# A change to a kernel

A Trainium2 kernel in Tile for eight cores. Each change is traced through the code before it is run; then its result is given, and at the end why.

## The inputs

From the reference program:

~~~python
D_MODEL = 1024
BATCH = 1
SEQ = 512
DEPTH = 1
EPS = 1e-6
GLA_HEADS = 4
GLA_DK = 64
GLA_DV = 128
GLA_GATE_RANK = 16
GLA_TAU = 16.0
GLA_CHUNK = 64
DSA_HEADS = 8
DSA_Q_RANK = 256
DSA_KV_RANK = 128
DSA_HEAD_DIM = 64
DSA_V_DIM = 64
IDX_HEADS = 8
IDX_DIM = 32
DSA_TOPK_MAX = 256
Q_BLOCK = 128
MLSTM_HEADS = 4
MLSTM_DQK = 64
MLSTM_DV = 128
MLSTM_CONV = 4
MLSTM_CHUNK = 64
N_EXPERTS = 64
TOP_K = 6
N_GROUPS = 8
TOPK_GROUPS = 4
EXPERT_FF = 256
SHARED_FF = 256
ROUTED_SCALE = 2.5
TOKEN_BLOCK = 128
GLA_QK = GLA_HEADS * GLA_DK
GLA_V = GLA_HEADS * GLA_DV
DSA_V = DSA_HEADS * DSA_V_DIM
MLSTM_QK = MLSTM_HEADS * MLSTM_DQK
MLSTM_V = MLSTM_HEADS * MLSTM_DV
IN_SIZES = (GLA_QK, GLA_QK, GLA_V, GLA_V, GLA_GATE_RANK,
            DSA_Q_RANK, DSA_KV_RANK, IDX_DIM, IDX_HEADS,
            MLSTM_QK, MLSTM_QK, MLSTM_V, MLSTM_HEADS, MLSTM_HEADS, MLSTM_V,
            3 * D_MODEL)
N_IN = sum(IN_SIZES)
kernel_name = 'hybrid_gla_dsa_mlstm_moe'
~~~

The reference program's inputs, by name, type and shape, before any split over the cores:

~~~text
x: bfloat16 [1, 512, 1024]
c: bfloat16 [1, 1024]
ada_w: bfloat16 [1, 1024, 6144]
ada_b: bfloat16 [1, 6144]
norm_mix: bfloat16 [1, 1024]
norm_ffn: bfloat16 [1, 1024]
w_in: bfloat16 [1, 1024, 6592]
gla_w_a2: bfloat16 [1, 16, 256]
gla_b_a: bfloat16 [1, 256]
gla_norm: bfloat16 [1, 512]
dsa_norm_q: bfloat16 [1, 256]
dsa_norm_kv: bfloat16 [1, 128]
dsa_w_uq: bfloat16 [1, 256, 8, 64]
dsa_w_uk: bfloat16 [1, 128, 8, 64]
dsa_w_uv: bfloat16 [1, 128, 8, 64]
dsa_w_qi: bfloat16 [1, 256, 8, 32]
mlstm_conv: bfloat16 [1, 4, 512]
mlstm_b_i: bfloat16 [1, 4]
mlstm_b_f: bfloat16 [1, 4]
mlstm_norm: bfloat16 [1, 512]
w_up_a: bfloat16 [1, 512, 1024]
w_up_b: bfloat16 [1, 512, 1024]
w_up_c: bfloat16 [1, 512, 1024]
w_o: bfloat16 [1, 1024, 1024]
router_w: bfloat16 [1, 1024, 64]
router_bias: bfloat16 [1, 64]
exp_w_gate: bfloat16 [1, 64, 1024, 256]
exp_w_up: bfloat16 [1, 64, 1024, 256]
exp_w_down: bfloat16 [1, 64, 256, 1024]
sh_w_gate: bfloat16 [1, 1024, 256]
sh_w_up: bfloat16 [1, 1024, 256]
sh_w_down: bfloat16 [1, 256, 1024]
norm_final: bfloat16 [1024]
~~~

## The kernel

This version passes the check below. Parts that the changes do not touch are left out, as marked.

~~~python
import ml_dtypes
import numpy as np
import concourse.bass as bass
import concourse.tile as tile
from concourse import mybir
F32 = mybir.dt.float32
BF = mybir.dt.bfloat16
F16 = mybir.dt.float16
I32 = mybir.dt.int32
ALU = mybir.AluOpType
ACT = mybir.ActivationFunctionType
AX = mybir.AxisListType
GROUPS = [list(range(8))]
NEG = -1.0e30
EPS = 1e-6
_DBG = None
def input_shard_spec():
    all8 = ("core_a", "core_b", "hbm")
    return {
        "ada_w": (None, None, all8),
        "ada_b": (None, all8),
    }
# ... lines 23 to 60 left out
def _core_table():
# ... lines 62 to 65 left out
    for r in range(8):
# ... lines 67 to 73 left out
        R = np.arange(8)
# ... lines 75 to 86 left out
        rows.append(np.concatenate(parts, axis=1))
    return np.stack(rows).astype(np.float32), off, np.stack(poss)
def kernel(tc, ins, outs):
    nc = tc.nc
    V, S, G, T = nc.vector, nc.scalar, nc.gpsimd, nc.tensor
    Q = nc.sync
# ... lines 93 to 99 left out
    for s_ in range(2):
# ... lines 101 to 116 left out
    h2d = nc.dram_tensor("h2d", [512, 1024], BF)
    pid = nc.sync.partition_id()
    def W(name):
        return ins[name]
    from contextlib import ExitStack
    outer = ExitStack()
    with outer:
        P = outer.enter_context(tc.tile_pool(name="persist", bufs=1))
        PS = outer.enter_context(tc.tile_pool(name="psum", bufs=2, space=bass.MemoryType.PSUM))
        PJ = outer.enter_context(tc.tile_pool(name="psumj", bufs=2, space=bass.MemoryType.PSUM))
        PD = outer.enter_context(tc.tile_pool(name="psumd", bufs=4, space=bass.MemoryType.PSUM))
        def ps(dt=F32):
            n = 512 if dt == F32 else 1024
            return PS.tile([128, n], dt, tag="ps", name="ps")
        def pj2(dt=F32):
            return PJ.tile([128, 512], dt, tag="pj", name="pj")
        def pq4(dt=F32):
            n = 512 if dt == F32 else 1024
            return PD.tile([128, n], dt, tag="pd", name="pd")
        def dbg(name, ap):
            if _DBG is not None:
                _DBG(nc, name, ap)
        wst_stack = ExitStack()
        WS = outer.enter_context(tc.tile_pool(name="wstream", bufs=4))
        L_ = outer.enter_context(tc.tile_pool(name="late", bufs=1))
        M_ = wst_stack.enter_context(tc.tile_pool(name="mixer", bufs=1))
        SC = wst_stack.enter_context(tc.tile_pool(name="scratch", bufs=4))
        def scr(shape, dt, name):
            return SC.tile(shape, dt, tag="s2k", name=name)
        def allgather(*pairs):
            with tc.collective(replica_groups=GROUPS, shared_outs=[d for d, _ in pairs], sems=1) as c:
                (recv,) = c.sems
                inc = 0
                for d, s_ in pairs:
                    inc += c.remote_dma_broadcast_einops(d, s_, remote_sem=recv, repeat="R p f -> S p R f")
                c.wait_inc(recv, inc, acquire=[d for d, _ in pairs])
        def alltoall(dst, src_, pat):
            with tc.collective(replica_groups=GROUPS, shared_outs=[dst], sems=1) as c:
                (recv,) = c.sems
                inc = c.remote_dma_broadcast_einops(dst, src_, remote_sem=recv, rearrange=pat)
                c.wait_inc(recv, inc, acquire=[dst])
        ms = ExitStack()
        ET = mybir.EngineType
        ms.enter_context(tc.manual_schedule(engines={ET.PE, ET.Activation, ET.DVE, ET.SP, ET.Pool}))
        rows1 = M_.tile([22, 128], BF, name="rows1")
        identb = P.tile([128, 128], BF, name="identb")
        xn = M_.tile([67, 1024], BF, name="xn")
# ... lines 164 to 170 left out
        def adachunk(i):
            t_ = WS.tile([128, 8, 520], BF, tag="w", name="adaw")
            Q.dma_start(t_[:, :, 0:384], W("ada_w")[0].rearrange("(k p) n -> p k n", p=128)[:, :, i * 384:i * 384 + 384])
            adaw.append(t_)
# ... lines 175 to 178 left out
        def wchunk(c0, c1, after=None):
            t_ = WS.tile([128, 8, 520], BF, tag="w", name="wch")
            if after is not None:
                S.copy(t_[0:1, 0, 0:1], after)
            Q.dma_start(t_[:, :, 0:c1 - c0], win[:, :, c0:c1])
            return t_
        w0 = wchunk(1552, 1976)
        rows = M_.tile([29, 128], BF, name="rows")
# ... lines 187 to 196 left out
        NR = n
        wsm = M_.tile([128, 8, 24], BF, name="wsm")
        wqi = M_.tile([128, 2, 256], BF, name="wqi", tag="wq")
        wa2 = M_.tile([16, 256], BF, name="wa2")
        bif = M_.tile([4, 2], BF, name="bif")
        convw = M_.tile([16, 128], BF, name="convw")
# ... lines 203 to 206 left out
        ctab = P.tile([128, ctab_np.shape[1]], F32, name="ctab")
        ptab = P.tile([128, ptab_np.shape[2]], F32, name="ptab")
        wuk = M_.tile([128, 512], BF, name="wuk")
        wuq = M_.tile([128, 2, 512], BF, name="wuq")
        wuv = M_.tile([128, 512], BF, name="wuv")
        fhb = M_.tile([128, 2, 128], BF, name="fhb")
        posb = M_.tile([2, 512], BF, name="posb")
        slb = M_.tile([2, 4, 128], BF, name="slb")
        def cc_(k):
            o, w = coff[k]
            return ctab[:, o:o + w]
        def pc_(k):
            o, w = poff[k]
            return ptab[:, o:o + w]
        ident = cc_("ident")
        onest = P.tile([128, 128], F32, name="onest")
        G.memset(onest[:], 1.0)
        ones = onest[:]
        z = M_.tile([128, 3, 64], F32, name="z")
        G.memset(z[:, 2, :], 0.0)
        STM = M_.tile([128, 260], F32, name="STM")
        G.memset(STM[:, 258:260], 0.0)
        E = M_.tile([128, 7, 2, 64], F32, name="E")
        G.memset(E[:, 0, :, :], 0.0)
        identh = P.tile([128, 128], F16, name="identh")
        G.tensor_copy(identh[:], identb[:])
        FILL = {}
        def fl(key, t_, c0=0):
            with nc.named_scope("fl." + key):
                for _ in range(FILL.get(key, 0)):
                    T.matmul(t_[:, c0:c0 + 128], identb[:], identb[:], start=True, stop=True)
        def rsqrt(pool, name, src_, w, parts=128, scale=None, eps=EPS):
            va = pool.tile([parts, w], F32, name=name + "_var")
            r = pool.tile([parts, w], F32, name=name + "_r")
            t_ = pool.tile([parts, w], F32, name=name + "_t")
# ... lines 242 to 253 left out
        ssq = M_.tile([67, 1], F32, name="ssq")
        pvt = ps(BF)
        T.transpose(pvt[:, 0:22], rows1[:], identb[0:22, 0:22])
        vec1 = P.tile([128, 22], F32, name="vec1")
        V.tensor_copy(vec1[:], pvt[:, 0:22])
        cst = M_.tile([128, 8], F32, name="cst")
# ... lines 260 to 262 left out
        chl = M_.tile([128, 8, 2], BF, name="chl")
# ... lines 264 to 273 left out
        mod_own = M_.tile([128, 6], F32, name="mod_own")
# ... lines 275 to 281 left out
        mod = P.tile([128, 8, 6], F32, name="mod")
# ... lines 283 to 286 left out
        dg = M_.tile([67, 2, 67], BF, name="dg")
# ... lines 288 to 290 left out
        def pxs(k):
            return pxr[k // 4][:, (k % 4) * 67:(k % 4) * 67 + 67]
# ... lines 293 to 298 left out
        wqd = M_.tile([128, 2, 8, 4, 32], BF, name="wqd", tag="a4")
        A1 = P.tile([128, 8], F32, name="A1")
        V.scalar_tensor_tensor(A1[:], sc1, 1.0, vec1[:, 14:22], op0=ALU.add, op1=ALU.mult)
        h = M_.tile([128, 8, 67], F32, name="h")
        HL = M_.tile([128, 8, 2, 64], BF, name="HL", tag="hl2")
        HH = M_.tile([128, 8, 2, 3], BF, name="HH")
# ... lines 305 to 315 left out
        vec = P.tile([128, 64], F32, name="vec")
# ... lines 317 to 319 left out
        def vv(k):
            o, c = roff[k]
            return vec[:, o:o + c]
        def accT(dst, lhs):
            for k in range(8):
                for hl in range(2):
                    T.matmul(dst, lhs(k), HL[:, k, hl, :], start=(k == 0 and hl == 0), stop=(k == 7 and hl == 1))
        def projA(wt, offs):
            pp = pj2()
            for i, o in enumerate(offs):
                accT(pp[:, i * 64:i * 64 + 64], lambda k, o=o: wt[:, k, o:o + 128])
            return pp
        def projF(wt):
            pp = pj2()
            for i in range(4):
                for k in range(8):
                    T.matmul(pp[:, i * 64:i * 64 + 64], wt[:, k, i * 128:i * 128 + 128], hh16[:, k, :], start=(k == 0), stop=(k == 7))
            return pp
        def projN(dst, wt):
            pp = pj2()
            for k in range(8):
                T.matmul(pp[:], HL[:, k, :, :].rearrange("p a t -> p (a t)"), wt[:, k, 0:512], start=(k == 0), stop=(k == 7))
            lo_ = scr([64, 512], F32, "projlo")
            S.copy(dst, pp[0:64, :])
            S.copy(lo_[:], pp[64:128, :])
            G.tensor_tensor(dst, dst, lo_[:], op=ALU.add)
        def v4(ap):
            return ap.rearrange("p (a t) -> p a t", t=64)
# ... lines 348 to 350 left out
        KKb = M_.tile([128, 64], BF, name="KKb")
# ... lines 352 to 354 left out
        KX = M_.tile([128, 8, 64], BF, name="KX")
# ... lines 356 to 359 left out
        c3h = M_.tile([128, 3, 64], BF, name="c3h")
        c3l = M_.tile([128, 3, 64], BF, name="c3l")
# ... lines 362 to 376 left out
        Qb = M_.tile([128, 512], BF, name="Qb", tag="q1")
        S.copy(Qb[:], pqi[:])
        V.tensor_tensor(Qb[64:128, :], pqi[64:128, :], Qb[64:128, :], op=ALU.subtract)
        wix = M_.tile([128, 4], F32, name="wix")
# ... lines 381 to 386 left out
        ckr = M_.tile([128, 64], F32, name="ckr")
# ... lines 388 to 390 left out
        sq3 = M_.tile([128, 3, 64], F32, name="sq3")
# ... lines 392 to 396 left out
        iacc = M_.tile([128, 512], F32, name="iacc", tag="f2")
        def idx(g):
            pi_ = pq4()
            if g == 0:
                fl("idx0", pi_)
            T.matmul(pi_[:], Qb[:, g * 128:g * 128 + 128], kxv, start=True, stop=True)
            RG = scr([128, 512], F32, "RG")
            S.activation(RG[:], pi_[:], ACT.Relu)
            if g:
                V.scalar_tensor_tensor(iacc[:], RG[:], wix[:, g:g + 1], iacc[:], op0=ALU.mult, op1=ALU.add)
            else:
                V.tensor_scalar(iacc[:], RG[:], wix[:, g:g + 1], None, op0=ALU.mult)
# ... lines 409 to 420 left out
        Iw = M_.tile([128, 256], F32, name="Iw")
# ... lines 422 to 425 left out
        cmm = M_.tile([128, 256], F32, name="cmm")
        G.tensor_scalar(cmm[:], pc_("cmask"), NEG, None, op0=ALU.add)
        ckv = M_.tile([128, 64], F32, name="ckv")
        KVH = M_.tile([128, 8, 64], BF, name="KVH")
        KVL = M_.tile([128, 8, 64], BF, name="KVL")
        rowp = M_.tile([4, 8, 64], F32, name="rowp")
        la = M_.tile([128, 3, 64], F32, name="la")
        lt = M_.tile([128, 3, 64], F32, name="lt")
        cum = M_.tile([128, 3, 64], F32, name="cum")
        dk = M_.tile([128, 2, 64], F32, name="dk")
        qdec = M_.tile([128, 2, 64], F32, name="qdec")
        hh16 = M_.tile([128, 8, 64], F16, name="hh16")
        STG = M_.tile([128, 258], F32, name="STG")
        cg = cum[:, 0:2, :]
        o = {}
        def g_kv():
            o["rqk"] = rqk = M_.tile([128, 128], F32, name="rqk")
            qva = M_.tile([128, 128], F32, name="qva")
            qt = M_.tile([128, 128], F32, name="qt")
# ... lines 445 to 459 left out
        def g_log():
            alrhl = M_.tile([16, 2, 64], BF, name="alrhl")
# ... lines 462 to 492 left out
        def g_topk():
            AB = M_.tile([128, 128], F32, name="AB")
            Iz = M_.tile([128, 256], F32, name="Iz")
# ... lines 496 to 502 left out
            Bt = M_.tile([128, 128], F32, name="Bt")
            V.tensor_copy(Bt[0:64, :], AB[64:128, :])
            V.tensor_copy(Bt[64:128, :], AB[0:64, :])
            mn = M_.tile([128, 136], F32, name="mn")
# ... lines 507 to 509 left out
            thr = M_.tile([128, 4], F32, name="thr")
# ... lines 511 to 514 left out
            cnt = M_.tile([128, 2], F32, name="cnt")
# ... lines 516 to 526 left out
            o["mneg"] = M_.tile([128, 256], BF, name="mneg", tag="q1")
# ... lines 528 to 530 left out
        def g_lat():
# ... lines 532 to 534 left out
            wukT = M_.tile([128, 4, 128], BF, name="wukT", tag="uk")
# ... lines 536 to 543 left out
            qhl = M_.tile([128, 4, 2, 2, 64], BF, name="qhl")
# ... lines 545 to 555 left out
            o["qlh"] = M_.tile([128, 512], BF, name="qlh", tag="wq")
            o["qll"] = M_.tile([128, 512], BF, name="qll")
# ... lines 558 to 562 left out
            o["ckn"] = ckn = M_.tile([128, 2, 4, 128], BF, name="ckn")
# ... lines 564 to 569 left out
        def g_att():
            ckh = KVH[:].rearrange("p r t -> p (r t)")
            ckl = KVL[:].rearrange("p r t -> p (r t)")
            pTs = M_.tile([128, 4, 512], F16, name="pTs", tag="a4")
            sx = M_.tile([128, 4, 4], F32, name="sx")
# ... lines 575 to 591 left out
            for g in range(4):
                pl = pls[g]
                V.tensor_reduce(sx[:, g, 0:1], pl[:], axis=AX.X, op=ALU.max, negate=True)
                pb = M_.tile([128, 512], F16, name="pb", bufs=4)
# ... lines 596 to 621 left out
            olh = M_.tile([128, 512], BF, name="olh", tag="uk")
            oll = M_.tile([128, 512], BF, name="oll")
# ... lines 624 to 632 left out
            o["obhl"] = obhl = M_.tile([128, 4, 2, 64], BF, name="obhl")
# ... lines 634 to 640 left out
        def g_proj():
            cw = M_.tile([128, 4, 4], F32, name="cw")
            pcw = PJ.tile([128, 1024], BF, tag="pj", name="pcw")
# ... lines 644 to 652 left out
            craw = M_.tile([128, 4, 67], F32, name="craw")
            S.copy(craw[:, :, 3:67], v4(pcr[:, 0:256]))
            S.activation(craw[:, :, 0:3], pcr[:, 256:268].rearrange("p (a t) -> p a t", t=3), ACT.Copy, scale=pc_("halo"))
            conv = M_.tile([128, 4, 64], F32, name="conv")
            ctmp = M_.tile([128, 4, 64], F32, name="ctmp")
# ... lines 658 to 669 left out
            o["vc"] = M_.tile([64, 512], F32, name="vc")
# ... lines 671 to 676 left out
            o["qs"] = M_.tile([128, 2, 64], F32, name="qs")
            o["ka"] = M_.tile([128, 2, 64], F32, name="kaT")
# ... lines 679 to 684 left out
            o["va"] = M_.tile([64, 512], F32, name="va")
# ... lines 686 to 688 left out
            gn = M_.tile([128, 8], F32, name="gn")
            S.activation(gn[:], vec[:, roff["gla_norm"][0]:roff["gla_norm"][0] + 8], ACT.Copy, scale=0.5)
            o["gga"] = gga = M_.tile([128, 4, 64], F32, name="gga")
            o["ggc"] = ggc = M_.tile([128, 4, 64], F32, name="ggc")
            gaS = M_.tile([128, 4, 64], F32, name="gaS")
# ... lines 694 to 702 left out
            o["gat"] = gat = M_.tile([128, 24, 64], F32, name="gat")
            for c in range(6):
# ... lines 705 to 708 left out
                else:
                    nm = ("w_up_c", "w_up_a", "w_up_b")[c - 3]
                    t_ = WS.tile([128, 4, 1024], BF, tag="w", name=nm)
# ... lines 712 to 718 left out
                yield
        def state_mm(dst, kn, vsrc, key):
            for i in range(2):
                p_ = ps()
                fl(key + str(i), p_)
                T.matmul(p_[:, 0:256], kn[:, i, :], vsrc[:, i * 256:i * 256 + 256], start=True, stop=True)
                for j in range(2):
                    S.copy(dst[64 * j:64 * j + 64, i * 128:i * 128 + 128], p_[64 * j:64 * j + 64, j * 128:j * 128 + 128])
        def g_ml():
# ... lines 728 to 731 left out
            o["aw"] = aw = M_.tile([64, 2, 4], F32, name="aw")
            S.copy(aw[:], pa[0:64, 0:8].rearrange("p (a b) -> p a b", b=4))
            yield
            qkc = M_.tile([128, 4, 64], F32, name="qkc")
# ... lines 736 to 739 left out
            o["qcm"] = qcm = M_.tile([128, 2, 2, 64], F32, name="qcm")
# ... lines 741 to 747 left out
            kws = M_.tile([64, 4, 64], F32, name="kws")
# ... lines 749 to 757 left out
            o["STMA"] = STMA = M_.tile([128, 8, 260], F32, name="STMA", tag="stma")
            allgather((STMA[:], STM[:]))
            yield
        def g_gla():
            G.tensor_tensor(dk[:], dk[:], o["ka"][:], op=ALU.mult)
            yield
            kdn = M_.tile([64, 2, 128], F32, name="kdn")
# ... lines 765 to 771 left out
            o["STGA"] = STGA = M_.tile([128, 8, 258], F32, name="STGA")
            allgather((STGA[:], STG[:]))
            yield
        def g_glai():
# ... lines 776 to 786 left out
            KE = M_.tile([128, 7, 2, 64], F32, name="KE")
            EM = M_.tile([128, 7, 2, 64], F32, name="EM")
            o["qdm"] = qdm = M_.tile([128, 2, 2, 64], F32, name="qdm")
# ... lines 790 to 798 left out
            o["PG"] = PG = M_.tile([64, 4, 64], F32, name="PG")
# ... lines 800 to 811 left out
        SS = None
        nst = M_.tile([128, 2], F32, name="nst")
        wM = M_.tile([128, 2, 8], F32, name="wM")
        wG = M_.tile([128, 2, 8], F32, name="wG")
        def g_cml():
            STMA = o["STMA"]
            tri = pc_("tri").rearrange("p (a b) -> p a b", b=8)
            mt = M_.tile([4, 8, 8], F32, name="mt")
            mr = M_.tile([4, 40], F32, name="mr")
# ... lines 821 to 834 left out
            o["rexp"] = rexp = M_.tile([4, 3, 4, 64], F32, name="rexp")
# ... lines 836 to 845 left out
            o["SS"] = SS = M_.tile([128, 2, 2, 128], F32, name="SS", tag="f2")
            nt = M_.tile([128, 2, 8], F32, name="nt")
            V.tensor_tensor(nt[:], wM[:], STMA[:, :, 256:258].rearrange("p r a -> p a r"), op=ALU.mult)
            V.tensor_reduce(nst[:], nt[:], axis=AX.X, op=ALU.add)
            pd_ = M_.tile([128, 7, 2, 128], F32, name="pd1", tag="pd")
# ... lines 851 to 855 left out
        def g_cgl():
            STGA = o["STGA"]
            SS = o["SS"]
            tri = pc_("tri").rearrange("p (a b) -> p a b", b=8)
            tg = M_.tile([128, 2, 8, 8], F32, name="tg")
# ... lines 861 to 866 left out
            pd_ = M_.tile([128, 7, 2, 128], F32, name="pd0", tag="pd")
# ... lines 868 to 872 left out
        def head_out(key, name, pnum, gg, add_den):
            sqn = M_.tile([128, 256], F32, name=name + "_sq")
# ... lines 875 to 883 left out
            else:
                dsum = M_.tile([128, 2], F32, name=name + "_ds")
                V.tensor_tensor(dsum[:], pst[:, 0:2], add_den, op=ALU.add)
                r = rsqrt(M_, name, dsum[:], 2, eps=1e-37)
            dgr = M_.tile([128, 2, 128], F32, name=name + "_dg")
# ... lines 889 to 895 left out
            tt_ = M_.tile([128, 256], F32, name=name + "_tt")
            V.tensor_tensor(tt_[:], pR[:, 0:256], gg[:].rearrange("p a t -> p (a t)"), op=ALU.mult)
            V.tensor_tensor(tt_[:], tt_[:], pnum[:, 0:256], op=ALU.mult)
            o[key] = hl_ = M_.tile([128, 4, 2, 64], BF, name=name + "_hl")
# ... lines 900 to 903 left out
        def g_mout():
# ... lines 905 to 910 left out
            Wm = M_.tile([64, 4, 64], F32, name="Wm")
# ... lines 912 to 924 left out
            enm = M_.tile([128, 2], F32, name="enm")
            S.activation(enm[:], psc[:, 256:258], ACT.Exp)
            qcw = M_.tile([128, 256], F32, name="qcw")
            V.tensor_tensor(qcw[:], qcm[:].rearrange("p i j t -> p (i j t)"), wie[:], op=ALU.mult)
            PM = M_.tile([64, 4, 64], F32, name="PM")
# ... lines 930 to 942 left out
            dn = M_.tile([128, 2], F32, name="dn")
# ... lines 944 to 948 left out
        def g_gout():
            po = pq4()
            fl("o1", po)
            va, PG, SS, qdm = o["va"], o["PG"], o["SS"], o["qdm"]
            for hh in range(4):
                T.matmul(po[:, hh * 64:hh * 64 + 64], va[:, hh * 128:hh * 128 + 128], PG[:, hh, :], start=True, stop=False)
                T.matmul(po[:, hh * 64:hh * 64 + 64], SS[:, 0, hh // 2, :], qdm[:, hh // 2, hh % 2, :], start=False, stop=True)
            yield
            yield from head_out("oahl", "oar", po, o["gga"], None)
        mix = M_.tile([128, 8, 64], F32, name="mix")
        def g_up():
            for bi, (nm, key, gsec) in enumerate((("w_up_c", "ochl", 2), ("w_up_a", "oahl", 0))):
                wt = o[nm]
                hl_ = o[key]
                for hf in range(2):
# ... lines 964 to 975 left out
                    if bi:
                        V.tensor_tensor(mix[:, sl_, :], mix[:, sl_, :], dst, op=ALU.add)
                    yield
        xT = P.tile([128, 8, 64], F32, name="xT")
        g1h = P.tile([128, 8], F32, name="g1h")
        A2 = P.tile([128, 8], F32, name="A2")
        def g_misc():
            pxt = ps()
            for k in range(8):
                T.matmul(pxt[:, k * 64:k * 64 + 64], xn[0:64, k * 128:k * 128 + 128], identb[0:64, 0:64], start=True, stop=True)
            S.copy(xT[:], v4(pxt[:]))
            G.tensor_scalar(g1h[:], g1, 0.5, None, op0=ALU.mult)
            G.tensor_scalar(A2[:], sc2, 1.0, None, op0=ALU.add)
            G.tensor_tensor(A2[:], A2[:], vv("norm_ffn"), op=ALU.mult)
            yield
        gens = dict(T=g_topk(), Z=g_log(), K=g_kv(), L=g_lat(), A=g_att(), P=g_proj(), M=g_ml(), G=g_gla(), I=g_glai(),
                    m=g_cml(), g=g_cgl(), O=g_mout(), o=g_gout(), U=g_up(), X=g_misc())
        def emit(seq):
            for ch in seq.split():
                nrep = 1
                if ch[0].isdigit():
                    nrep, ch = int(ch[:-1]), ch[-1]
                for _ in range(nrep):
                    next(gens[ch])
        emit("K Z T T Z T T T P T T L Z T T P Z T M I T T M P I L G T P M L T M T G T A T G T P m A A P A A A I P A m I A g m g A O I g O A I P P I O o O O o O o P P o O P X o U U U U")
        wos = []
        for hf in range(2):
            wo = WS.tile([128, 8, 512], BF, tag="w", name="wo")
            Q.dma_start(wo[:], W("w_o")[0].rearrange("(k p) n -> p k n", p=128)[:, :, hf * 512:hf * 512 + 512])
            wos.append(wo)
        rw = L_.tile([128, 8, 64], BF, name="rw")
        Q.dma_start(rw[:], W("router_w")[0].rearrange("(k p) n -> p k n", p=128))
        rbb = L_.tile([64, 64], BF, name="rbb")
        Q.dma_start(rbb[:], W("router_bias")[0:1, :].broadcast_to([64, 64]))
        mt = L_.tile([128, 28], F32, name="mt")
# ... lines 1011 to 1014 left out
        def mine(src_, i):
            return src_[bass.ds(pid, 1), i, :, :, :].rearrange("o p k n -> p (o k) n")
        ews = []
        for i in range(2):
            t_ = WS.tile([128, 8, 520], BF, tag="w", name="ewt")
            Q.dma_start(t_[:, :, 0:256], mine(wgs, i))
            Q.dma_start(t_[:, :, 256:512], mine(wus, i))
            ews.append(t_)
        shgu = WS.tile([128, 8, 520], BF, tag="w", name="shgu")
        wt, obhl, gat = o["w_up_b"], o["obhl"], o["gat"]
        mixhl = M_.tile([128, 8, 2, 64], BF, name="mixhl", tag="hl2")
        for hf in range(2):
# ... lines 1027 to 1038 left out
            S.copy(mixhl[:, sl_, 0, :], mix[:, sl_, :])
            V.tensor_tensor(mixhl[:, sl_, 1, :], mix[:, sl_, :], mixhl[:, sl_, 0, :], op=ALU.subtract)
        x2 = P.tile([128, 8, 64], F32, name="x2")
        sq2 = scr([128, 8, 64], F32, "sq2")
# ... lines 1043 to 1045 left out
        for hf in range(2):
            pu = pq4()
            fl("wo%d" % hf, pu)
            pus.append(pu)
            for i in range(4):
                for k in range(8):
# ... lines 1052 to 1054 left out
        for hf in range(2):
# ... lines 1056 to 1064 left out
            V.tensor_tensor(xa[:, sl_, :], x2[:, sl_, :], A2[:, sl_].unsqueeze(2).to_broadcast([128, 4, 64]), op=ALU.mult)
        dbg("x2", x2[:].rearrange("p a b -> p (a b)"))
        r2 = rsqrt(M_, "r2", pr2[:, 0:64], 64, 128, 1.0 / 1024)
        h2h = P.tile([128, 8, 64], BF, name="h2h")
        h2l = L_.tile([128, 8, 64], BF, name="h2l")
        for hf in range(2):
            sl_ = slice(4 * hf, 4 * hf + 4)
            V.tensor_tensor(xa[:, sl_, :], xa[:, sl_, :], r2[:].unsqueeze(1).to_broadcast([128, 4, 64]), op=ALU.mult)
            for k in range(4 * hf, 4 * hf + 4):
                if hf == 0:
                    S.activation(h2h[:, k, :], xa[:, k, :], ACT.Identity, bias=sh2[:, k:k + 1])
                else:
                    V.tensor_scalar(h2h[:, k, :], xa[:, k, :], sh2[:, k:k + 1], None, op0=ALU.add)
        H2 = P.tile([128, 8, 8, 64], BF, name="H2")
        gsend = P.tile([128, 64], BF, name="gsend")
        ghi = P.tile([128, 64], BF, name="ghi")
        GT = P.tile([128, 8, 64], BF, name="GT")
# ... lines 1082 to 1085 left out
        hts_ = WS.tile([128, 8, 520], BF, tag="w", name="hts")
# ... lines 1087 to 1090 left out
        H2f = H2[:].rearrange("p r k t -> p r (k t)")
        moe_x = ExitStack()
        cc1 = moe_x.enter_context(tc.collective(replica_groups=GROUPS, shared_outs=[H2f, h2d[:], GT[:]], sems=3))
        if True:
            sem1, sem2, sem3 = cc1.sems
            inc1 = cc1.remote_dma_broadcast_einops(H2f, h2h[:].rearrange("p k t -> p (k t)"), remote_sem=sem1, repeat="R p f -> S p R f")
            inc2 = cc1.remote_dma_broadcast_einops(h2d[:].rearrange("(r t) (a b) -> r t a b", t=64, a=2), hts, remote_sem=sem2,
                                                 repeat="R t a b -> S R t a b")
            cc1.wait_inc(sem1, inc1, acquire=[H2f])
            cc1.wait_inc(sem2, inc2, acquire=[h2d[:]])
        for k in range(8):
            V.scalar_tensor_tensor(h2l[:, k, :], xa[:, k, :], sh2[:, k:k + 1], h2h[:, k, :], op0=ALU.add, op1=ALU.subtract)
        wst_stack.close()
        x_stack = ExitStack()
        X2 = x_stack.enter_context(tc.tile_pool(name="moe", bufs=1, reuse_waits="tile"))
        b_stack = ExitStack()
        X = b_stack.enter_context(tc.tile_pool(name="blocks", bufs=1, reuse_waits="tile"))
        EW = X.tile([128, 6, 8, 512], BF, name="EW")
        WD = X.tile([128, 6, 2, 1024], BF, name="WD")
        def ewload(i):
            Q.dma_start(EW[:, i, :, 0:256], mine(wgs, i + 2))
            Q.dma_start(EW[:, i, :, 256:512], mine(wus, i + 2))
        ewload(0)
        V.tensor_copy(EW[0:1, 1, 0, 0:1], h2l[0:1, 7, 0:1])
        QG = X.tile([7, 2, 512], F16, name="QG")
# ... lines 1116 to 1121 left out
        sc_ = L_.tile([64, 64], F32, name="sc_")
        S.activation(sc_[:], prt[0:64, 0:64], ACT.Exp, scale=-1.0)
        V.tensor_scalar(sc_[:], sc_[:], 1.0, None, op0=ALU.add)
        V.reciprocal(sc_[:], sc_[:])
        sel = L_.tile([64, 64], F32, name="sel")
        V.tensor_tensor(sel[:], sc_[:], rbb[:], op=ALU.add)
        g8 = L_.tile([64, 8, 8], F32, name="g8")
        for g in range(8):
            V.max(g8[:, g, :], sel[:, 8 * g:8 * g + 8])
        gsc = L_.tile([64, 24], F32, name="gsc")
# ... lines 1132 to 1137 left out
        t8 = L_.tile([64, 16], F32, name="t8")
        V.max(t8[:, 0:8], sel[:])
        gtd = L_.tile([64, 2, 64], F32, name="gtd")
        gts = gtd[:, 0, :]
        V.scalar_tensor_tensor(gts, sel[:], t8[:, 5:6], sc_[:], op0=ALU.is_ge, op1=ALU.mult, accum_out=t8[:, 8:9])
        V.reciprocal(t8[:, 9:10], t8[:, 8:9])
        V.tensor_scalar(gts, gts, t8[:, 9:10], 2.5, op0=ALU.mult, op1=ALU.mult)
        dbg("gts", gts)
        V.tensor_copy(gtd[:, 1, :], gts)
        def gate_exchange():
            pgt = ps()
            T.transpose(pgt[:, 0:64], gtd[:].rearrange("p a e -> p (a e)"), ident[0:64, 0:64])
            V.tensor_copy(ghi[:], pgt[:, 0:64])
            V.tensor_copy(gsend[0:64, :], ghi[0:64, :])
            V.tensor_tensor(gsend[64:128, :], pgt[64:128, 0:64], ghi[64:128, :], op=ALU.subtract)
            inc3 = cc1.remote_dma_broadcast_einops(GT[:], gsend[:], remote_sem=sem3, repeat="R p f -> S p R f")
            cc1.wait_inc(sem3, inc3, acquire=[GT[:]])
            moe_x.close()
        def more():
            S.copy(EW[0:1, 2, 0, 0:1], gsend[0:1, 0:1])
            for i in range(2, 6):
                ewload(i)
        def wload(i, b):
            G.tensor_copy(WD[0:1, i, 0, 0:1], idis[b][0:1, 0:1])
            Q.dma_start(WD[:, i, :, :], mine(wds, i + 2))
        def late():
# ... lines 1164 to 1166 left out
            shd_ = WS.tile([128, 8, 520], BF, tag="w", name="shd")
            wdd_ = WS.tile([128, 8, 520], BF, tag="w", name="wdd")
# ... lines 1169 to 1172 left out
            for i in range(2):
                for f in range(2):
                    Q.dma_start(wdd[:, i, f, :, :], W("exp_w_down")[0].rearrange("(i c) (k p) (h n) -> c i p k h n", c=8, p=128, h=2)
                                [bass.ds(pid, 1), i, :, f, :, :].rearrange("o p h n -> p (o h) n"))
            return shd, wdd
        AT = X2.tile([128, 2, 2, 512], BF, name="AT")
        sgs = {}
        WARM = {"h": 4}
        def warm(key, t_):
            for _ in range(WARM.get(key, 0)):
                T.matmul(t_[:], identb[:], H2[:, :, 0, :], start=True, stop=True)
        def ffn(e, f, part, *mid, at=3, later=False):
# ... lines 1185 to 1188 left out
            for k in range(8):
                T.matmul(pg[:], wt_[:, k, 256 * part + f * 128:256 * part + f * 128 + 128], H2[:, :, k, :], start=(k == 0), stop=(k == 7))
                if k == at:
                    for m in mid:
                        m()
            if part == 0:
                sg = X.tile([128, 512], F32, name="sg", tag="sg", bufs=4)
                S.activation(sg[:], pg[:], ACT.Silu)
                sgs[e, f] = sg
            else:
                def times():
                    V.tensor_tensor(sgs[e, f][:], sgs[e, f][:], pg[:], op=ALU.mult)
                if later:
                    return times
                times()
        selb = X.tile([128, 2, 128], BF, name="selb")
        G.tensor_copy(selb[:], pc_("selE")[:, 0:2].unsqueeze(2).to_broadcast([128, 2, 128]))
        selS = X.tile([128, 6], BF, name="selS")
        G.tensor_copy(selS[:], pc_("selE")[:, 2:8])
        def gating(e):
            pgb = ps()
            T.matmul(pgb[:], selb[:, e, :], GTf, start=True, stop=True)
            for f in range(2):
                V.tensor_tensor(AT[:, e, f, :], sgs.pop((e, f))[:], pgb[:], op=ALU.mult)
        msk = X.tile([6, 512], F32, name="msk")
        cum = X.tile([6, 512], F32, name="cum")
        sm = X.tile([6, 16], F32, name="sm")
        eq = X.tile([6, 8], F32, name="eq")
        eqh = X.tile([6, 8], F16, name="eqh")
        eqb = X.tile([7, 8, 128], F16, name="eqb")
        G.memset(eqb[:].rearrange("p b s -> p (b s)"), 1.0)
        ei = X.tile([1, 9], I32, name="ei")
        GI = X2.tile([128, 8, 512], BF, name="GI")
        YB = X2.tile([128, 8, 1024], BF, name="YB")
        nblk, base = sm[:, 4:5], sm[:, 5:6]
        def count():
            pgo = ps()
            T.matmul(pgo[0:6, :], selS[:], GTf, start=True, stop=True)
            V.tensor_single_scalar(msk[:], pgo[0:6, :], 0.0, op=ALU.is_gt)
            S.copy(QG[0:6, 1, :], pgo[0:6, :])
            V.tensor_tensor_scan(cum[:], msk[:], msk[:], 0.0, op0=ALU.add, op1=ALU.max)
            V.tensor_scalar(sm[:, 0:4], mt[0:6, 16:20], cum[:, 511:512], None, op0=ALU.is_lt)
            V.tensor_reduce(nblk, sm[:, 0:4], axis=AX.X, op=ALU.add)
        def place():
            pb = ps()
            T.matmul(pb[0:6, 0:1], mt[0:6, 20:26], nblk, start=True, stop=True)
            V.tensor_copy(base, pb[0:6, 0:1])
            V.tensor_scalar(sm[:, 6:7], base, 128.0, None, op0=ALU.mult)
            V.scalar_tensor_tensor(QG[0:6, 0, :], cum[:], sm[:, 6:7], msk[:], op0=ALU.add, op1=ALU.mult)
            V.tensor_tensor(sm[:, 7:8], base, nblk, op=ALU.add)
            V.tensor_scalar(sm[:, 8:16], mt[0:6, 8:16], base, None, op0=ALU.is_ge)
            V.scalar_tensor_tensor(eq[:], mt[0:6, 8:16], sm[:, 7:8], sm[:, 8:16], op0=ALU.is_lt, op1=ALU.mult)
            V.tensor_copy(eqb[0:6, :, :], eq[:].unsqueeze(2).to_broadcast([6, 8, 128]))
        def which():
            pe = ps()
            T.matmul(pe[0:1, 0:8], mt[0:6, 26:27], eq[:], start=True, stop=True)
            T.matmul(pe[0:1, 8:9], mt[0:6, 27:28], nblk, start=True, stop=True)
            V.tensor_copy(ei[:], pe[0:1, 0:9])
        xb2 = X2.tile([128, 8, 64], F32, name="xb2")
        def shared():
            psh = ps()
            for m in range(4):
                for k in range(8):
                    T.matmul(psh[:, m * 64:m * 64 + 64], shgu[:, k, m * 128:m * 128 + 128], h2h[:, k, :],
                             start=(k == 0), stop=(k == 7))
            shs = X.tile([128, 128], F32, name="shs")
            S.activation(shs[:], psh[:, 0:128], ACT.Silu)
            sha = X.tile([128, 2, 64], BF, name="sha")
            V.tensor_tensor(sha[:].rearrange("p a t -> p (a t)"), shs[:], psh[:, 128:256], op=ALU.mult)
            return sha
        def shared2(sha):
            psd = ps()
            for m in range(8):
                for k in range(2):
                    T.matmul(psd[:, m * 64:m * 64 + 64], shd[:, k, m // 4, (m % 4) * 128:(m % 4) * 128 + 128], sha[:, k, :], start=(k == 0), stop=(k == 1))
            for m in range(8):
                V.scalar_tensor_tensor(xb2[:, m, :], psd[:, m * 64:m * 64 + 64], g2[:, m:m + 1], x2[:, m, :], op0=ALU.mult, op1=ALU.add)
        xgs = {}
        idis = {}
        def spread(b):
# ... lines 1269 to 1273 left out
            junk = X.tile([128, 512], F32, name="junk", tag="junk", bufs=1)
            val = X.tile([128, 2], F32, name="val", tag="val", bufs=4)
            idi = X.tile([128, 1], I32, name="idi", tag="idi", bufs=8)
            sbc = X.tile([128, 512], F16, name="sbc", tag="sbc", bufs=3)
# ... lines 1278 to 1281 left out
            xg = X.tile([128, 1024], BF, name="xg", tag="xg", bufs=8)
# ... lines 1283 to 1287 left out
        WHY = "position of one of the six experts, a sum over a one-hot column"
        def stA(b):
            pxs_ = [PJ.tile([128, 1024], BF, tag="pj", name="pxt") for _ in range(2)]
            xg = xgs.pop(b)
            for k in range(8):
                T.transpose(pxs_[k // 4][:, (k % 4) * 128:(k % 4) * 128 + 128], xg[:, k * 128:k * 128 + 128], identb[:])
            xa_ = X.tile([128, 512], BF, name="xta", tag="xta", bufs=2)
            xb_ = X.tile([128, 512], BF, name="xtb", tag="xtb", bufs=2)
            S.copy(xa_[:], pxs_[0][:, 0:512])
            V.tensor_copy(xb_[:], pxs_[1][:, 0:512])
            st["x", b] = xa_, xb_
        def load(b):
            st["e", b] = nc.values_load(ei[0:1, b:b + 1], engines=[ET.PE], min_val=0, max_val=5, skip_runtime_bounds_check_because=WHY)
        def stB(b):
            if b:
                load(b)
            e = st["e", b]
            xt = st.pop(("x", b))
            pa = pq4()
            warm("b%d" % b, pa)
            for k in range(8):
                T.matmul(pa[:], xt[k // 4][:, (k % 4) * 128:(k % 4) * 128 + 128], EW[:, bass.ds(e, 1), k, :].rearrange("p o n -> p (o n)"),
                         start=(k == 0), stop=(k == 7))
            act(b, pa, None)
        def act(b, pa, gate):
            sg = X.tile([128, 256], F32, name="sgb", tag="sgb", bufs=2)
            S.activation(sg[:], pa[:, 0:256], ACT.Silu)
            ab = X.tile([128, 256], BF, name="ab", tag="ab", bufs=2)
            if gate is None:
                V.tensor_tensor(ab[:], sg[:], pa[:, 256:512], op=ALU.mult)
            else:
                V.scalar_tensor_tensor(ab[:], sg[:], gate, pa[:, 256:512], op0=ALU.mult, op1=ALU.mult)
            st["a", b] = ab
        def stC(b):
            ab = st.pop(("a", b))
            pt = ps(BF)
            for f in range(2):
                T.transpose(pt[:, f * 128:f * 128 + 128], ab[:, f * 128:f * 128 + 128], identb[:])
            at = X.tile([128, 256], BF, name="at", tag="at", bufs=2)
            V.tensor_copy(at[:], pt[:, 0:256])
            st["t", b] = at
        def stD(b):
            at = st.pop(("t", b))
            e = st.pop(("e", b))
            for hf in range(2):
# ... lines 1333 to 1339 left out
                if hf:
                    V.tensor_copy(YB[:, b, 512:1024], py[:])
                else:
                    S.copy(YB[:, b, 0:512], py[:])
        def crowded():
            gtk = X.tile([128, 4, 6], F32, name="gtk")
# ... lines 1346 to 1351 left out
            with tc.For_i(0, 4, 1) as j:
                pys = [pj2(), pj2()]
                xt = X.tile([128, 1024], BF, name="xt", tag="xg", bufs=8)
                V.tensor_copy(xt[:].rearrange("p (k r t) -> p k r t", k=8, r=2),
                              H2[:, bass.ds(j * 2, 2), :, :].rearrange("p r k t -> p k r t"))
                gj = X.tile([128, 6], F32, name="gj")
                V.tensor_copy(gj[:], gtk[:, bass.ds(j, 1), :].rearrange("p o e -> p (o e)"))
                for hf in range(2):
                    T.matmul(pys[hf][:], GI[:, 7, 0:128], H2[:, :, 0, :], start=True, stop=False)
                with tc.For_i(0, 6, 1) as e:
                    pa = pq4()
                    for k in range(8):
# ... lines 1364 to 1388 left out
        wload(0, 0)
        ffn(1, 1, 0, lambda: spread(1))
        wload(1, 1)
        wload(2, 1)
        ffn(1, 1, 1, lambda: spread(2), lambda: load(0))
        wload(3, 2)
        wload(4, 2)
# ... lines 1396 to 1422 left out
        nb = nc.values_load(ei[0:1, 8:9], engines=[ET.PE, ET.Activation, ET.DVE, ET.Pool, ET.SP], min_val=0, max_val=24,
                            skip_runtime_bounds_check_because="six experts of at most four blocks each")
        with tc.If(nb > 8):
            crowded()
        b_stack.close()
        X = x_stack.enter_context(tc.tile_pool(name="tail", bufs=1, reuse_waits="tile"))
        nfd = X.tile([128, 8, 128], F32, name="nfd")
        for m in range(8):
            G.tensor_scalar(nfd[:, m, :], ident, vv("norm_final")[:, m:m + 1], None, op0=ALU.mult)
        on = X.tile([64, 1024], BF, name="on")
        OA = [X.tile([64, 8, 512], BF, name="OA%d" % i) for i in range(2)]
        yt = X.tile([128, 8, 64], F32, name="yt")
        ysq = X.tile([128, 8, 64], F32, name="ysq")
        pss = pj2()
        pts = [PJ.tile([128, 512], F32, tag="pj", name="ptr")]
        epst = X.tile([64, 1], F32, name="epst")
        V.memset(epst[:], EPS)
        r3 = X.tile([64, 1], F32, name="r3")
        S.activation(r3[:], epst[:], ACT.Sqrt)
        pieces = [(0, 2), (2, 4), (4, 6), (6, 7), (7, 8)]
        YRs = []
        def down(a, b, mid=None):
            Y = X.tile([128, b - a, 512], BF, name="Y", tag="Y%d" % (b - a), bufs=2)
            for d in range(a, b):
                py = pq4()
                for e in range(2):
                    for f in range(2):
                        T.matmul(py[:], wdd[:, e, f, d // 4, (d % 4) * 128:(d % 4) * 128 + 128], AT[:, e, f, :],
                                 start=(e == 0 and f == 0), stop=False)
                if mid and d == a:
                    mid()
                for b_ in range(8):
                    T.matmul(py[:], YB[:, b_, d * 128:d * 128 + 128], GI[:, b_, :], start=False, stop=(b_ == 7))
                S.copy(Y[:, d - a, :], py[:])
            YR = X.tile([128, 8, b - a, 64], BF, name="YR", tag="YR%d" % (b - a), bufs=2)
            alltoall(YR[:], Y[:].rearrange("p a (s t) -> p a s t", t=64), "R p a S t -> S p R a t")
            YRs.append(YR)
        def reduce_a(i):
            a, b = pieces[i]
            n_ = (b - a) * 64
            pr = ps()
            for r in range(8):
                T.matmul(pr[:, 0:n_], identb[:], YRs[i][:, r, :, :].rearrange("p a t -> p (a t)"), start=(r == 0), stop=(r == 7))
            for d in range(a, b):
                V.scalar_tensor_tensor(yt[:, d, :], pr[:, (d - a) * 64:(d - a) * 64 + 64], g2[:, d:d + 1], xb2[:, d, :],
                                       op0=ALU.mult, op1=ALU.add)
            S.activation(ysq[:, a:b, :], yt[:, a:b, :], ACT.Square)
        def reduce_b(i):
            a, b = pieces[i]
            for d in range(a, b):
                if d == 4:
                    pts.append(pq4())
                T.matmul(pts[d // 4][0:64, (d % 4) * 128:(d % 4) * 128 + 128], yt[:, d, :], nfd[:, d, :], start=True, stop=True)
            for d in range(a, b):
                T.matmul(pss[0:64, 0:1], ysq[:, d, :], ones[:, 0:1], start=(d == 0), stop=(d == 7))
        np_ = len(pieces)
        for i, (a, b) in enumerate(pieces):
            down(a, b, (lambda i=i: reduce_b(i - 2)) if i > 1 else None)
            if i:
                reduce_a(i - 1)
        reduce_b(np_ - 2)
        reduce_a(np_ - 1)
        reduce_b(np_ - 1)
        dbg("yt", yt[:].rearrange("p a b -> p (a b)"))
        S.activation(r3[:], pss[0:64, 0:1], ACT.Sqrt, bias=epst[:], scale=1.0 / 1024)
        V.reciprocal(r3[:], r3[:])
        outv = out[0].rearrange("(r t) d -> t r d", t=64)
        S.activation(on[:, 0:512], pts[0][0:64, :], ACT.Copy, scale=r3[:])
        V.tensor_scalar(on[:, 512:1024], pts[1][0:64, :], r3[:], None, op0=ALU.mult)
        with tc.collective(replica_groups=GROUPS, shared_outs=[OA[0][:], OA[1][:]], sems=2) as cc2:
            incs = []
            for i in range(2):
                incs.append(cc2.remote_dma_broadcast_einops(OA[i][:], on[:, i * 512:i * 512 + 512], remote_sem=cc2.sems[i],
                                                            repeat="R p f -> S p R f"))
            for i in range(2):
                cc2.wait_inc(cc2.sems[i], incs[i], acquire=[OA[i][:]])
        for i in range(2):
            Q.dma_start(outv[:, :, i * 512:i * 512 + 512], OA[i][:])
        ms.close()
        x_stack.close()
~~~

## The check

Each version is built for the chip and then run in the instruction-level simulator with its race detector on. The run must end, and the outputs must be finite and agree with the reference within bounds. A version can fail by a data race, a semaphore race, a deadlock, NaN or inf, wrong values, a read of memory that it has not written, or a refusal by the build. The simulator fills memory that was never written with NaN and refuses most reads of bytes that still belong to an earlier tile. Tile gives a tile its slot at its first write; tiles of one tag take their slots in the order in which the code first writes them, while other ready work may be reordered; a deadlock over slots is found when the kernel is built. The race detector takes semaphore waits and drains, with what follows from them, as order. Queue order serves between TensorE's matmuls and transposes, except in the row-tile case below; on another engine it does not order a compute instruction's write after an earlier compute instruction's read, whatever the distance. It also counts as data races, when nothing orders them, two engines on one PSUM bank and 32-partition quadrant, reads included; two matmuls from different row tiles of one tiling mode into one bank and quadrant; and two Pool instructions in which different Q7 cores both read or both write the same 16 partitions, the cores being counted from each operand's start partition. A wait on an engine's compute instruction covers its earlier compute instructions. Most reads of SBUF or PSUM bytes last written under another tensor's name are refused, padding included.

## Change 1, to the kernel above

~~~diff
--- before.py
+++ after.py
@@ -1429,19 +1429,38 @@
         nfd = X.tile([128, 8, 128], F32, name="nfd")
         for m in range(8):
             G.tensor_scalar(nfd[:, m, :], ident, vv("norm_final")[:, m:m + 1], None, op0=ALU.mult)
-        on = X.tile([64, 1024], BF, name="on")
-        OA = [X.tile([64, 8, 512], BF, name="OA%d" % i) for i in range(2)]
+        cuts = [(0, 4), (4, 6), (6, 8)]
+        ons = [X.tile([64, (b - a) * 128 + 2 * (b == 8)], BF, name="on%d" % a) for a, b in cuts]
+        OA = X.tile([64, 8, 1026], BF, name="OA")
+        r3 = X.tile([64, 1], F32, name="r3")
+        r8 = X.tile([64, 8], F32, name="r8")
         yt = X.tile([128, 8, 64], F32, name="yt")
         ysq = X.tile([128, 8, 64], F32, name="ysq")
         pss = pj2()
         pts = [PJ.tile([128, 512], F32, tag="pj", name="ptr")]
         epst = X.tile([64, 1], F32, name="epst")
         V.memset(epst[:], EPS)
-        r3 = X.tile([64, 1], F32, name="r3")
-        S.activation(r3[:], epst[:], ACT.Sqrt)
+        epsw = X.tile([64, 1], F32, name="epsw")
+        S.activation(epsw[:], epst[:], ACT.Sqrt)
         pieces = [(0, 2), (2, 4), (4, 6), (6, 7), (7, 8)]
-        YRs = []
-        def down(a, b, mid=None):
+        YRs = [X.tile([128, 8, b - a, 64], BF, name="YR%d" % a) for a, b in pieces]
+        tail_x = ExitStack()
+        cc2 = tail_x.enter_context(tc.collective(replica_groups=GROUPS, shared_outs=[OA[:]] + [y_[:] for y_ in YRs],
+                                                 sems=len(pieces) + len(cuts)))
+        def gather(i):
+            a, b = cuts[i]
+            pt_ = pts[a // 4][0:64, a % 4 * 128:a % 4 * 128 + (b - a) * 128]
+            V.tensor_copy(ons[i][:, 0:(b - a) * 128], pt_)
+            if b == 8:
+                S.activation(epsw[:], pss[0:64, 0:1], ACT.Sqrt, bias=epst[:], scale=1.0 / 1024)
+                V.reciprocal(r3[:], epsw[:])
+                V.tensor_copy(ons[i][:, 256:257], r3[:])
+                V.tensor_tensor(ons[i][:, 257:258], r3[:], ons[i][:, 256:257], op=ALU.subtract)
+            sem = cc2.sems[len(pieces) + i]
+            dst = OA[:, :, a * 128:a * 128 + ons[i].shape[1]]
+            n_ = cc2.remote_dma_broadcast_einops(dst, ons[i][:], remote_sem=sem, repeat="R p f -> S p R f")
+            return lambda: cc2.wait_inc(sem, n_, acquire=[dst])
+        def down(i, a, b, mid=None):
             Y = X.tile([128, b - a, 512], BF, name="Y", tag="Y%d" % (b - a), bufs=2)
             for d in range(a, b):
                 py = pq4()
@@ -1454,9 +1473,10 @@
                 for b_ in range(8):
                     T.matmul(py[:], YB[:, b_, d * 128:d * 128 + 128], GI[:, b_, :], start=False, stop=(b_ == 7))
                 S.copy(Y[:, d - a, :], py[:])
-            YR = X.tile([128, 8, b - a, 64], BF, name="YR", tag="YR%d" % (b - a), bufs=2)
-            alltoall(YR[:], Y[:].rearrange("p a (s t) -> p a s t", t=64), "R p a S t -> S p R a t")
-            YRs.append(YR)
+            sem = cc2.sems[i]
+            n_ = cc2.remote_dma_broadcast_einops(YRs[i][:], Y[:].rearrange("p a (s t) -> p a s t", t=64), remote_sem=sem,
+                                                 rearrange="R p a S t -> S p R a t")
+            cc2.wait_inc(sem, n_, acquire=[YRs[i][:]])
         def reduce_a(i):
             a, b = pieces[i]
             n_ = (b - a) * 64
@@ -1475,28 +1495,31 @@
                 T.matmul(pts[d // 4][0:64, (d % 4) * 128:(d % 4) * 128 + 128], yt[:, d, :], nfd[:, d, :], start=True, stop=True)
             for d in range(a, b):
                 T.matmul(pss[0:64, 0:1], ysq[:, d, :], ones[:, 0:1], start=(d == 0), stop=(d == 7))
-        np_ = len(pieces)
+        waits = []
+        def mid(i):
+            reduce_b(i)
+            if i:
+                waits.append(gather(i - 1))
         for i, (a, b) in enumerate(pieces):
-            down(a, b, (lambda i=i: reduce_b(i - 2)) if i > 1 else None)
+            down(i, a, b, (lambda i=i: mid(i - 2)) if i > 1 else None)
             if i:
                 reduce_a(i - 1)
-        reduce_b(np_ - 2)
-        reduce_a(np_ - 1)
-        reduce_b(np_ - 1)
-        dbg("yt", yt[:].rearrange("p a b -> p (a b)"))
-        S.activation(r3[:], pss[0:64, 0:1], ACT.Sqrt, bias=epst[:], scale=1.0 / 1024)
-        V.reciprocal(r3[:], r3[:])
+        reduce_b(3)
+        reduce_a(4)
+        reduce_b(4)
+        waits.append(gather(2))
+        for w in waits:
+            w()
+        tail_x.close()
         outv = out[0].rearrange("(r t) d -> t r d", t=64)
-        S.activation(on[:, 0:512], pts[0][0:64, :], ACT.Copy, scale=r3[:])
-        V.tensor_scalar(on[:, 512:1024], pts[1][0:64, :], r3[:], None, op0=ALU.mult)
-        with tc.collective(replica_groups=GROUPS, shared_outs=[OA[0][:], OA[1][:]], sems=2) as cc2:
-            incs = []
-            for i in range(2):
-                incs.append(cc2.remote_dma_broadcast_einops(OA[i][:], on[:, i * 512:i * 512 + 512], remote_sem=cc2.sems[i],
-                                                            repeat="R p f -> S p R f"))
-            for i in range(2):
-                cc2.wait_inc(cc2.sems[i], incs[i], acquire=[OA[i][:]])
-        for i in range(2):
-            Q.dma_start(outv[:, :, i * 512:i * 512 + 512], OA[i][:])
+        V.tensor_tensor(r8[:], OA[:, :, 1024], OA[:, :, 1025], op=ALU.add)
+        for r in range(8):
+            o_, s_ = OA[:, r, 0:1024], r8[:, r:r + 1]
+            if r in (3, 7):
+                S.activation(o_, o_, ACT.Copy, scale=s_)
+            else:
+                V.tensor_scalar(o_, o_, s_, None, op0=ALU.mult)
+            if r % 4 == 3:
+                Q.dma_start(outv[:, r - 3:r + 1, :], OA[:, r - 3:r + 1, 0:1024])
         ms.close()
         x_stack.close()
~~~

### Trace

1. The diff, hunk by hunk.
 - Tiles: `on`, `OA0` and `OA1` become `ons` ([64,512], [64,256], [64,258] BF) and one `OA` [64,8,1026] BF. `r8` and `epsw` are new and `r3` moves up. `YRs` becomes five separate tiles instead of tags `YR2`/`YR1` with two buffers.
 - Collective: one `cc2` opens before the loop with 5+3 = 8 semaphores and closes at `tail_x.close()`. Five alltoall collectives and the old final one go.
 - `gather(i)`: copies `pts` columns to `ons[i]`, sends them to a column slice of `OA`, and returns its wait for later.
 - `down(i, a, b, mid)`: sends on `cc2.sems[i]` and waits at once.
 - Loop: `mid(i)` calls `reduce_b(i)`, then `gather(i-1)` when i > 0.
 - End: deferred waits, close, `r8`, in-place scaling of `OA` rows, two output DMAs.

2. Which `pts` columns are complete at each gather?
 - Trip 2 calls `mid(0)`: `reduce_b(0)` covers d 0,1 with no gather.
 - Trip 3 calls `mid(1)`: `reduce_b(1)` covers d 2,3, then `gather(0)` with cut (0,4) reads `pts[0][0:64, 0:512]`. All four column blocks are written.
 - Trip 4 calls `mid(2)`: `reduce_b(2)` covers d 4,5, appending `pts[1]` at d == 4. `gather(1)` reads columns 0:256 of it.
 - After the loop, `reduce_b(3)` writes d=6, `reduce_b(4)` writes d=7, and `gather(2)` reads columns 256:512.
 Each read has its writer ahead of it in the code.

3. PSUM. Does `gather(1)` reading `pts[1]` meet the later matmul of d=6 into the same bank? DVE reads and TensorE writes one bank and quadrant, within one tensor. Tile's bank tracker serializes any same-bank pair of two engines within a tensor, so the pair is ordered. The Trainium skill's PSUM page says that `first_mm` clears bits over the whole bank, not data. Each block here is a single matmul with `start=True, stop=True`, so columns 0:256 keep their values. The accumulating `pss` sits in its own PJ tile; PJ has two buffers, for `pss` and `pts[0]`.

4. PD slots. `pts.append(pq4())` happens inside trip 4, after the first matmul of the `py` for d=7. No `pq4()` follows. The earlier `py` slots are freed by `S.copy(Y[...], py[:])`. Four slots suffice for one `py` and one `pts[1]`, so no slot cycle appears.

5. Values of the final scale. Formerly `on` held bf16(pts·r3). Now `ons` holds bf16(pts), and the scale comes after the exchange. On `b == 8`, `epsw` = sqrt(pss/1024 + eps) and `r3` is its reciprocal. Column 256 of `ons[2]` gets bf16(r3); column 257 gets `r3[:]` minus that. The receiver adds the two into F32 `r8`, about 16 bits of precision. The output gets one extra bf16 rounding. Partition t and slot r of `OA` belong to token t of core r, and `r8[:, r:r+1]` scales exactly row r. The numbers agree.

6. Widths and columns. The `dst` slices are 0:512, 512:768, and 768:768+258 = 1026. They tile the row with no overlap, and columns 1024 and 1025 carry hi and lo. A row is 2052 bytes and offsets are multiples of 2, so element alignment holds. All of `OA[:, R, :]` is written by sender R before any local read.

7. Is a read of `OA` possible before the data lands? `waits` receives `gather(0)`, `gather(1)` and `gather(2)`; all three run before `tail_x.close()`, each with `acquire=[dst]`. The three acquired slices cover the tile. Each gather has its own semaphore, `cc2.sems[5+i]`, and each alltoall `cc2.sems[i]`, so no wait can be met by another transfer's increments.

8. Does the partial `dst` fit `shared_outs=[OA[:]]`? The earlier `cc1` sends into a rearranged view of `h2d[:]`, so a view as destination is already in use; acquiring only part of a shared output is not shown there. No printed line refuses it. This stays an open builder question.

9. Deadlock. With one collective open, can a core wait for a peer that waits for it? Every core sends piece i before waiting on it. `gather(0)`'s send stands between the wait on piece 2 and the send of piece 3. It needs the DVE copy, hence `reduce_b(1)`, hence `reduce_a(1)`, hence YR of piece 1, already waited for. `gather(1)` similarly needs piece 2, received before. All gather waits come after all sends. `cc1` also stays open over other work with one send delayed. No cycle.

10. Receiving buffers. Formerly `YR` reused two slots; now each piece has its own, so a peer that runs ahead cannot overwrite data still being read. `shared_outs` names all five tiles and `OA`, so the collective knows which peers' bytes are to be free. These lie over the closed "blocks" pool, whose reuse waits are Tile's.

11. Source reuse. Pieces 0, 1 and 2 share `Y2` with two buffers, so piece 2's `S.copy` into slot 0 must follow piece 0's send having read it. The five collective exits that stood between them are gone. Does something else order it? The send is an access traced by Tile on `Y`, and a tile's release depends on all its accessors, so the slot passes on only after the send. The same holds for `Y1`, used twice with two buffers and thus not reused. The `ons` tiles are written once each.

12. Space. `ons` 2052 bytes against 2048; `OA` 16416 against 16384; `YRs` 8192 against 2·2048 + 2·1024 = 6144. Growth is near 2.1 KiB, in room where `EW` alone held 49152 bytes.

13. Final operations. `r8` reads two strided [64,8] views starting at partition 0: legal for VectorE. Scaling is in place with identical patterns; ScalarE takes rows 3 and 7, VectorE the others, all disjoint and all leaving columns 1024:1026 alone. The DMA after r = 3 takes rows 0 to 3, that after r = 7 rows 4 to 7; Tile's tracked dependencies hold each until both engines' writes end. Source and destination shapes are both [64,4,1024] in BF, as the previous bf16 store was.

14. Names. `epsw` is written by the warm-up Sqrt and again in `gather(2)`; `r3` is first written by the reciprocal, before its reads. `YRs[i]` exists for each index. `mid` inside `down` is the parameter; the lambda refers to the function.

15. Weighing. No fault was found in values, order, slots or space. The riskiest new accesses are the gathers into slices of `OA` under a long-open collective, closed by `for w in waits: w()` ahead of `tail_x.close()`, and the reuse of `Y`, closed by release after all accessors. The remaining doubt is the builder's view of a partial acquire. The forecast is that the version will pass.

Verdict before the run: it passes the check (chance of passing: 75 in 100).

### Result

The version passed the check.

## Why change 1 passed

A near version produced NaN or inf:

~~~text
concourse.bass_interp.WorkerFailure: Worker process crashed during simulation: 5 (exit code 1), 6 (exit code 1)
Worker 5 raised bass_rust.NonfiniteError: on6_3052 has 1 nan elements, 0.006056201550387597%
(The other workers' errors are in this exception's `raised`, and on stderr.)
~~~

From that version to this one:

~~~diff
--- before.py
+++ after.py
@@ -1433,5 +1433,6 @@
         ons = [X.tile([64, (b - a) * 128 + 2 * (b == 8)], BF, name="on%d" % a) for a, b in cuts]
         OA = X.tile([64, 8, 1026], BF, name="OA")
-        r3 = ons[2][:, 256:258].bitcast(F32)
+        r3 = X.tile([64, 1], F32, name="r3")
+        r8 = X.tile([64, 8], F32, name="r8")
         yt = X.tile([128, 8, 64], F32, name="yt")
         ysq = X.tile([128, 8, 64], F32, name="ysq")
@@ -1453,5 +1454,7 @@
             if b == 8:
                 S.activation(epsw[:], pss[0:64, 0:1], ACT.Sqrt, bias=epst[:], scale=1.0 / 1024)
-                V.reciprocal(r3, epsw[:])
+                V.reciprocal(r3[:], epsw[:])
+                V.tensor_copy(ons[i][:, 256:257], r3[:])
+                V.tensor_tensor(ons[i][:, 257:258], r3[:], ons[i][:, 256:257], op=ALU.subtract)
             sem = cc2.sems[len(pieces) + i]
             dst = OA[:, :, a * 128:a * 128 + ons[i].shape[1]]
@@ -1510,6 +1513,7 @@
         tail_x.close()
         outv = out[0].rearrange("(r t) d -> t r d", t=64)
+        V.tensor_tensor(r8[:], OA[:, :, 1024], OA[:, :, 1025], op=ALU.add)
         for r in range(8):
-            o_, s_ = OA[:, r, 0:1024], OA[:, r, 1024:1026].bitcast(F32)
+            o_, s_ = OA[:, r, 0:1024], r8[:, r:r + 1]
             if r in (3, 7):
                 S.activation(o_, o_, ACT.Copy, scale=s_)
~~~

The riskiest place is `r3`, which must travel inside a BF tile together with the columns of `ons[2]`. In the passing version `V.tensor_copy(ons[i][:, 256:257], r3[:])` stores its rounded value and `V.tensor_tensor(ons[i][:, 257:258], r3[:], ons[i][:, 256:257], op=ALU.subtract)` the remainder. Both are genuine bf16 numbers, finite whenever `r3` is, and `r8` adds them back in F32.

The near version wrote the reciprocal through `r3 = ons[2][:, 256:258].bitcast(F32)`. Its two halves are then read as bf16. The low half is arbitrary mantissa bits; where its eight exponent bits are all ones and its fraction is not zero, it is a NaN pattern. The message fits: `on6` is `ons[2]` (a = 6), which has 64 × 258 = 16512 elements, and 1/16512 is 0.0060562%. With 64 rows a core, about one in 256 odds per row makes a hit on two of eight workers plausible; the message names only the tile, but the low half lies at the lower address, column 256, and the repair, which alters only columns 256 and 257 of that tile, removes the NaN.

The rule is that, for most reads, an element that is nonfinite in the dtype of the view through which an instruction or a DMA reads it stops the run; the send reads `ons[i][:]` with no bitcast, so as BF. On a chip the bits would probably have been copied unharmed (not run).

The waits hold because each `acquire=[dst]` makes later reads of `OA` wait for the count.

The trace in hindsight. The right forecast did not rest on the decisive point: step 5 described the high and low columns but never asked whether raw F32 bits could be read through a BF view.

Step 4: "after the first matmul of the py for d=7" is false; `mid()` follows four matmuls (two e times two f).

Step 9: "stands between the wait on piece 2 and the send of piece 3" treats `cc2.wait_inc` as holding something, as does step 1's "waits at once"; it executes nothing, and the real wait is in `reduce_a`'s reads of `YRs`.

Step 11: "The five collective exits that stood between them" is false; two lay between piece 0's send and piece 2's copy. Its claim that Tile traces the send on `Y` was a guess.

The pass settles, for the simulator, step 8's partial acquire and step 11's `Y` reuse.

To carry over. When a change packs an F32 value into a BF tile by `bitcast`, ask whether either half can be a bf16 NaN pattern, since the simulator checks elements in the dtype of the view that reads them, which is BF where the read takes no bitcast; a rounded value plus its remainder stays finite.
